# A change to a kernel

A Trainium2 kernel in Tile. Each change is traced through the code before it is run; then its result is given, and at the end why.

## The inputs

From the reference program:

~~~python
D_MODEL = 2048
BATCH = 1
SEQ = 256
DEPTH = 2
N_EVEN = (DEPTH + 1) // 2
N_ODD = DEPTH // 2
NORM_EPS = 1e-6
NEG_INF = -1e30
ROPE_THETA = 10000.0
D_FF = 4 * D_MODEL
NSA_HEADS = 8
NSA_KV_HEADS = 2
NSA_GROUP = NSA_HEADS // NSA_KV_HEADS
NSA_DH = 128
CMP_LEN = 32
CMP_STRIDE = 16
SLC_LEN = 64
SLC_TOPN = 16
WIN = 512
Q_BLOCK = 128
SLC_FORCE = 1e4
NSA_W = NSA_HEADS * NSA_DH
NSA_KV_W = NSA_KV_HEADS * NSA_DH
NSA_COLS = NSA_W + 6 * NSA_KV_W + 3 * NSA_HEADS
RW_HEADS = 16
RW_DH = 64
RW_W = RW_HEADS * RW_DH
RW_DECAY_LORA = 96
RW_A_LORA = 96
RW_G_LORA = 256
RW_LNX_EPS = 64e-5
RW_COLS = 3 * RW_W + RW_DECAY_LORA + RW_A_LORA + RW_G_LORA
LRU_W = 1024
LRU_BLOCKS = 8
LRU_BW = LRU_W // LRU_BLOCKS
CONV_W = 4
LRU_C = 8.0
HG_HEADS = 8
HG_DK = 128
HG_DV = 128
HG_KW = HG_HEADS * HG_DK
HG_VW = HG_HEADS * HG_DV
HG_CHUNK = 64
EVEN_COLS = NSA_COLS + RW_COLS
ODD_COLS = 2 * LRU_W + 2 * HG_KW + 2 * HG_VW
MIX_EVEN = NSA_W + RW_W
MIX_ODD = LRU_W + HG_VW
~~~

The reference program's inputs, by name, type and shape:

~~~text
x: float32 [1, 256, 2048]
norm_mix: float32 [2, 2048]
norm_mlp: float32 [2, 2048]
w_ff1: float32 [2, 2048, 8192]
w_ff2: float32 [2, 8192, 2048]
w_in_a: float32 [1, 2048, 6104]
w_out_a: float32 [1, 2048, 2048]
nsa_qk_gain: float32 [1, 4, 128]
nsa_cmp_w: float32 [1, 2, 32, 128, 128]
nsa_cmp_pe: float32 [1, 2, 32, 128]
rw_mu: float32 [1, 3520]
rw_w0: float32 [1, 1024]
rw_w2: float32 [1, 96, 1024]
rw_a0: float32 [1, 1024]
rw_a2: float32 [1, 96, 1024]
rw_g2: float32 [1, 256, 1024]
rw_k_k: float32 [1, 1024]
rw_k_a: float32 [1, 1024]
rw_r_k: float32 [1, 16, 64]
rw_lnx_w: float32 [1, 1024]
rw_lnx_b: float32 [1, 1024]
w_in_b: float32 [1, 2048, 6144]
w_out_b: float32 [1, 2048, 2048]
lru_conv_w: float32 [1, 4, 1024]
lru_conv_b: float32 [1, 1024]
lru_wa: float32 [1, 8, 128, 128]
lru_ba: float32 [1, 1024]
lru_wx: float32 [1, 8, 128, 128]
lru_bx: float32 [1, 1024]
lru_lambda: float32 [1, 1024]
hg_lb: float32 [2, 1024]
hg_norm: float32 [1, 1024]
~~~

## The kernel

This version passes the check below. Parts that the changes do not touch are left out, as marked.

~~~python
import math
from contextlib import ExitStack
import numpy as np
import concourse.bass as bass
import concourse.tile as tile
from concourse import mybir
from concourse._compat import with_exitstack
F32 = mybir.dt.float32
F32R = mybir.dt.float32r
U32 = mybir.dt.uint32
AF = mybir.ActivationFunctionType
ALU = mybir.AluOpType
AX = mybir.AxisListType
PSUM = bass.MemoryType.PSUM
DRAM = bass.MemoryType.DRAM
P = 128
T = 256
D = 2048
KT = D // P
NEG = -1.0e30
EPS = 1e-6
DECAY = -math.exp(-0.5)
SCALE = 128.0 ** -0.5
LN_EXP = "natural_log_exp_and_others"
_PAR = [
    ("gmix0", 16), ("gmlp0", 16), ("gmix1", 16), ("gmlp1", 16),
    ("mu", 28), ("w0", 8), ("a0", 8), ("k_k", 8), ("k_a", 8), ("r_k", 8), ("lnx_w", 8), ("lnx_b", 8),
    ("qk_gain", 4), ("pe", 64),
    ("conv_w", 32), ("conv_b", 8), ("ba", 8), ("bx", 8), ("lam", 8),
    ("lb0", 8), ("lb1", 8), ("hg_norm", 8),
]
_CON = [
    ("ident", 128), ("bones", 128), ("ones", 128), ("pair", 128),
    ("ropec", 256), ("ropes", 256), ("reset", 256), ("zd", 256), ("cadd", 32), ("cmul", 32),
    ("cropec", 32), ("cropes", 32), ("sum4", 32),
]
def _cols(spec):
    at, out = 0, {}
    for name, n in spec:
        out[name] = (at, at + n)
        at += n
    return out, at
PAR, NPAR = _cols(_PAR)
CON, NCON = _cols(_CON)
HG_LEVELS = (1, 2, 4, 8, 16, 32)
@with_exitstack
def kernel_body(
    ctx: ExitStack,
    tc: tile.TileContext,
    xT: bass.AP,
    w_in0: bass.AP,
    w_in1: bass.AP,
    w_out0: bass.AP,
    w_out1: bass.AP,
    w_ff1: bass.AP,
    w_ff2: bass.AP,
    params: bass.AP,
    consts: bass.AP,
    hgmask: bass.AP,
    rw_w2: bass.AP,
    rw_a2: bass.AP,
    rw_g2: bass.AP,
    cmp_w: bass.AP,
    lru_w: bass.AP,
    outT: bass.AP,
):
    nc = tc.nc
    V, A, M, G = nc.vector, nc.scalar, nc.tensor, nc.gpsimd
    cst = ctx.enter_context(tc.tile_pool(name="cst", bufs=1))
    wraw = ctx.enter_context(tc.tile_pool(name="wraw", bufs=4))
    wspl = ctx.enter_context(tc.tile_pool(name="wspl", bufs=2))
    big = ctx.enter_context(tc.tile_pool(name="big", bufs=4))
    ev = ctx.enter_context(tc.tile_pool(name="ev", bufs=2))
    pmm = ctx.enter_context(tc.tile_pool(name="pmm", bufs=2, space=PSUM))
    pg = ctx.enter_context(tc.tile_pool(name="pg", bufs=2, space=PSUM))
    dram = ctx.enter_context(tc.tile_pool(name="dram", bufs=1, space=DRAM))
    par = cst.tile([P, NPAR], F32, name="par")
    con = cst.tile([P, NCON], F32, name="con")
    A.preload_act_table_set(LN_EXP)
    nc.scalar.dma_start(par, params)
    def p_(name, j=None, n=1):
        a, b = PAR[name]
        return par[:, a:b] if j is None else par[:, a + j : a + j + n]
    def c_(name):
        a, b = CON[name]
        return con[:, a:b]
    ident, bones, ones = c_("ident"), c_("bones"), c_("ones")
    epst = cst.tile([P, 4], F32, name="epst")
    G.memset(epst[:, 0:1], EPS)
# ... lines 90 to 93 left out
    def bank(name, tag="ga"):
        return pg.tile([P, 512], F32, tag=tag, name=name)
    def half_of(pool, name):
        return pool.tile([P, 8, 512], F32R, tag="half", name=name)
    def operand(pool, name):
        return [t[:, k] for t in (half_of(pool, f"{name}_{h}") for h in range(2)) for k in range(8)]
    def load(src, h, name, pool=None):
        raw = (pool or wraw).tile([P, 8, P], F32, tag="raw", name=f"raw_{name}_{h}")
        nc.sync.dma_start(raw, src[:, h * 1024 : (h + 1) * 1024].rearrange("p (b c) -> p b c", c=P))
        return raw
    def split(raw, h, name):
        wh = wspl.tile([P, 8, P], F32R, tag="wh", name=f"wh_{name}_{h}")
        A.copy(wh, raw)
        wl = wspl.tile([P, 8, P], F32R, tag="wl", name=f"wl_{name}_{h}")
        V.tensor_sub(wl, raw, wh)
        return wh, wl
    def stream(src, name, pool=None):
        out = []
        for h in range(2):
            with tc.high_priority():
                out.append(split(load(src, h, name, pool if h else None), h, name))
        return out
    def behind():
        return tc.high_priority(-120)
    def mm3(ps, wh, wl, mv, first, last, folded=False):
        if folded:
            M.matmul(ps[:, :T], wh, mv[:, :T], start=first, stop=False)
            M.matmul(ps[:, :T], wh, mv[:, T:], start=False, stop=False)
        else:
            M.matmul(ps, wh, mv, start=first, stop=False)
        M.matmul(ps[:, :T], wl, mv[:, :T], start=False, stop=last)
    def narrow(name):
        ps = bank(f"nar_{name}")
        tc.keep_in_program_order(M.matmul(ps[:, 0:P], ident[0:64], ident[0:64], start=True, stop=True))
    def unit(src, mv, name, folded=False, tag=None, parts=None, pool=None, part_at=None):
        ps = bank(f"mm_{name}", tag) if tag else pmm.tile([P, 512], F32, tag="mm", name=f"mm_{name}")
        parts = parts or stream(src, name, pool)
        for k in range(KT):
            wh, wl = parts[k // 8]
            if k == part_at:
                M.matmul(ps, wh[:, k % 8], mv[k], start=False, stop=False)
                narrow(name)
                tc.keep_in_program_order(M.matmul(ps[:, :T], wl[:, k % 8], mv[k][:, :T], start=False, stop=False))
                continue
            mm3(ps, wh[:, k % 8], wl[:, k % 8], mv[k], k == 0, k == KT - 1, folded)
        return ps
    def evac(ps, name):
        t = ev.tile([P, T], F32, tag="t", name=f"t_{name}")
        s = ev.tile([P, T], F32, tag="s", name=f"s_{name}")
        with tc.high_priority():
            A.copy(t, ps[:, T:])
            V.tensor_add(s, ps[:, :T], t)
        return s
    def sigmoid(dst, src, bias=0.0):
        V.tensor_scalar(dst, src, bias, -80.0, op0=ALU.add, op1=ALU.max)
        A.activation(dst, dst, AF.Exp, scale=-1.0)
        A.activation(dst, dst, AF.Ln, bias=one_b[: dst.shape[0]])
        A.activation(dst, dst, AF.Exp, scale=-1.0)
    def act_set(name):
        return tc.keep_in_program_order(A.preload_act_table_set(name))
    def split_to(dst, src):
        A.copy(dst[:, :T], src)
        V.tensor_sub(dst[:, T:], src, dst[:, :T])
    def rsqrt_of(dst, src, scale, bias, name, pool):
        l = pool.tile([src.shape[0], src.shape[1]], F32, tag="rsl", name=f"l_{name}", bufs=2 if pool.name == "pn" else 1)
        A.activation(l, src, AF.Ln, bias=bias[: src.shape[0]], scale=scale)
        A.activation(dst, l, AF.Exp, scale=-0.5)
    def prepare(hx, j, x, gain):
        A.activation(hx[j][:, :T], x, AF.Copy, scale=p_(gain, j))
        V.scalar_tensor_tensor(hx[j][:, T:], x, p_(gain, j), hx[j][:, :T], ALU.mult, ALU.subtract)
    def square_sum(acc, j, x, name):
        if j == 0:
            A.activation(acc, x, AF.Square)
            return
        sq = ev.tile([P, T], F32, tag="sq", name=f"sq_{name}_{j}")
        A.activation(sq, x, AF.Square)
        V.tensor_add(acc, acc, sq)
    def rstd_of(acc, name):
        ps = bank(f"ms_{name}")
        M.matmul(ps[:, :T], ones, acc, start=True, stop=True)
        v = ev.tile([P, T], F32, tag="t", name=f"v_{name}")
        V.tensor_scalar(v, ps[:, :T], 1.0 / D, EPS, op0=ALU.mult, op1=ALU.add)
        r0 = ev.tile([P, T], F32, tag="s", name=f"r0_{name}")
        rsqrt_of(r0, v, 1.0, zero_b, name, ev)
        q = ev.tile([P, T], F32, tag="sq", name=f"q_{name}")
        V.tensor_mul(q, r0, r0)
        V.scalar_tensor_tensor(q, q, -0.5, v, ALU.mult, ALU.mult)
        r = ev.tile([P, T], F32, tag="rstd", name=f"rstd_{name}")
        V.scalar_tensor_tensor(r, q, 1.5, r0, ALU.add, ALU.mult)
        return r
    zer = cst.tile([P, 1], F32, name="zer")
    G.memset(zer, 0.0)
    zero_b = zer
    def norm(name):
        acc = ev.tile([P, T], F32, tag="acc", name=f"acc_{name}", bufs=1)
        hx = operand(big, f"hx_{name}")
        return acc, hx
    def touch(acc, hx, j, x, gain, name):
        prepare(hx, j, x, gain)
        square_sum(acc, j, x, name)
    def layer0_mix():
        with ExitStack() as st:
            mx = st.enter_context(tc.tile_pool(name="mx", bufs=1))
            acc, hx = norm("a0")
            rwp_d = dram.tile([P, 8, 4, 512], F32, name="rwp_d")
            pm_d = dram.tile([P, 8, 4, 2, P], F32, name="pm_d")
            wts = mx.tile([P, 8, 4], F32, name="wts", bufs=1)
            z_d = dram.tile([P, 32, 32], F32, name="z_d")
            gate = mx.tile([P, T], F32, name="gate", bufs=1)
            nb = mx.tile([P, 32, 32], F32, name="nb", bufs=1)
            yr = half_of(big, "yr")
            cw = big.tile([P, 4, 8, P], F32, tag="half", name="cw")
            def load_cw(w):
                nc.sync.dma_start(cw.rearrange("p b l e -> p b (l e)"), cmp_w[w].rearrange("b p n -> p b n"))
            with tc.tile_pool(name="pa", bufs=1) as pa:
                xi = [pa.tile([P, 8, T], F32, tag="rwp", name=f"xi_{i}", bufs=2) for i in range(2)]
                raws = []
                first = []
                with tc.high_priority(10**6):
                    for i in range(2):
                        for b in range(4):
                            nc.sync.dma_start(xi[i][:, 2 * b : 2 * b + 2], xT[:, 8 * i + 2 * b : 8 * i + 2 * b + 2])
                        raws.append(load(w_in0[0], i, "i0_0"))
                    for i in range(2):
                        raws.append(load(w_in0[1], i, "i0_1"))
                    nc.sync.dma_start(con, consts)
                    def squares(i):
                        sq = pa.tile([P, 4, T], F32, tag="pm", name=f"sq_a0_{i}", bufs=2)
                        A.activation(sq, xi[i // 2][:, 4 * (i % 2) : 4 * (i % 2) + 4], AF.Square)
                        V.tensor_add(sq[:, 0:2], sq[:, 0:2], sq[:, 2:4])
                        if i == 0:
                            V.tensor_add(acc, sq[:, 0], sq[:, 1])
                        else:
                            V.tensor_add(sq[:, 0], sq[:, 0], sq[:, 1])
                            V.tensor_add(acc, acc, sq[:, 0])
                    parts = []
                    for i in range(2):
                        for j in range(8):
                            prepare(hx, 8 * i + j, xi[i][:, j], "gmix0")
                            if j == 3:
                                parts.append(split(raws[i], i, "i0_0"))
                    first.append(unit(None, hx, "i0_0", parts=parts))
                    squares(0)
                    parts = [split(raws[2], 0, "i0_1")]
                    squares(1)
                    parts.append(split(raws[3], 1, "i0_1"))
                    first.append(unit(None, hx, "i0_1", parts=parts))
                    squares(2)
                    squares(3)
                    rstd = rstd_of(acc, "a0")
                first.append(unit(w_in0[2], hx, "i0_2", tag="ga"))
                first.append(unit(w_in0[3], hx, "i0_3", tag="gb"))
                rwkv_a(pa, gate, hx, scaled_by(rstd), rwp_d, pm_d, wts, nb, first, load_cw)
            with tc.tile_pool(name="pb", bufs=1) as pb, tc.tile_pool(name="pn", bufs=1) as pn:
                rw_solve(pb, nb, z_d)
                rwkv_b(pb, rwp_d, pm_d, z_d, wts, yr)
                kv = nsa_keys(pn, mx, hx, scaled_by(rstd), gate, cw, load_cw)
                yn = half_of(big, "yn")
                for j in range(8):
                    nsa_head(pn, mx, hx, scaled_by(rstd), kv, j, yn)
        return [t[:, k] for t in (yn, yr) for k in range(8)]
    def scaled_by(rstd, folded=False):
        def scaled(ps, out, name):
            if folded:
                with tc.high_priority():
                    V.tensor_mul(out, ps[:, :T], rstd)
            else:
                s = evac(ps, name)
                V.tensor_mul(out, s, rstd)
        return scaled
    def rwkv_a(pa, gate, hx, scaled, rwp_d, pm_d, wts, nb, first, load_cw):
        def tl(tag, shape=(P, T), bufs=1, name=None):
            return pa.tile(list(shape), F32, tag=tag, name=name or tag, bufs=bufs)
        def shifted(u, name, mu, out, rows=P):
            ub = tl("ub", (P, T + 1), 3, name=f"ub_{name}")
            G.memset(ub[:, 0:1], 0.0)
            scaled(first[u] if u < 4 else unit(w_in0[u], hx, f"i0_{u}"), ub[:, 1:], name)
            d = tl("d", bufs=2, name=f"d_{name}")
            V.tensor_sub(d[:rows], ub[:rows, 0:T], ub[:rows, 1:])
            V.scalar_tensor_tensor(out[:rows], d[:rows], p_("mu", mu)[:rows], ub[:rows, 1:], ALU.mult, ALU.add)
            return ub
        wl = tl("wl")
        ubw = shifted(0, "wl", 24, wl, 96)
        al = tl("al")
        shifted(1, "al", 25, al, 96)
        th = tl("th")
        sigmoid(gate[96:120], ubw[96:120, 1:])
        act_set("tanh_and_derivative")
        tc.keep_in_program_order(A.activation(th[:96], wl[:96], AF.Tanh))
        act_set(LN_EXP)
        sgl = tl("sgl", (P, 2, T))
# ... lines 285 to 288 left out
        for j in range(8):
            if j == 4:
                load_cw(0)
            bk_ = lambda name: bank(name, ("ga", "gb", "gc")[j % 3])
            rwp = tl("rwp", (P, 4, 512), 2, name=f"rwp_{j}")
            ar = rwp[:, :, 0:128].rearrange("p c (w t) -> p c w t", w=2)
            pm = tl("pm", (P, 4, 2, P), 2, name=f"pm_{j}")
            js = slice(j * P, (j + 1) * P)
            w2j = tl("w2j", (P, P), 2, name=f"w2_{j}")
            nc.scalar.dma_start(w2j[:96], rw_w2[:, js])
            a2j = tl("a2j", (P, P), 2, name=f"a2_{j}")
            nc.scalar.dma_start(a2j[:96], rw_a2[:, js])
            ps = bk_(f"lora_{j}")
            M.matmul(ps[:, :T], w2j[:96], th[:96], start=True, stop=True)
            sg = tl("sg", bufs=2, name=f"sg_{j}")
            sigmoid(sg, ps[:, :T], bias=p_("w0", j))
            ps2 = bk_(f"lora2_{j}")
            M.matmul(ps2[:, :T], a2j[:96], al[:96], start=True, stop=True)
            aa = tl("aa", bufs=2, name=f"aa_{j}")
            sigmoid(aa, ps2[:, :T], bias=p_("a0", j))
            cs = tl("cs", bufs=2, name=f"cs_{j}")
            V.tensor_tensor_scan(cs, c_("reset"), sg, 0.0, ALU.mult, ALU.add)
# ... lines 311 to 316 left out
            A.activation(wx, cs, AF.Exp, scale=DECAY)
            A.copy(wts[:, j], w.rearrange("p (c t) -> p c t", c=4)[:, :, 63])
            r = tl("r", bufs=2, name=f"r_{j}")
            shifted(4 + 3 * j, f"r{j}", j, r)
# ... lines 321 to 326 left out
            with behind():
# ... lines 328 to 334 left out
                rs = tl("rs", name=f"krs_{j}")
                rsqrt_of(rs, ssm, 1.0, zero_b, f"k{j}", pa)
                kkn = tl("kkn", name=f"kkn_{j}")
                V.scalar_tensor_tensor(kkn, k, p_("k_k", j), rs, ALU.mult, ALU.mult)
# ... lines 339 to 350 left out
                V.scalar_tensor_tensor(rk, r, p_("r_k", j), kf, ALU.mult, ALU.mult)
                psb = bk_(f"bon_{j}")
                M.matmul(psb[:, :T], bones, rk, start=True, stop=True)
                bv = tl("kf", name=f"bv_{j}")
                V.tensor_mul(bv, psb[:, :T], v)
                g2j = tl("g2j", (P, 2, P), 2, name=f"g2_{j}")
                nc.scalar.dma_start(g2j, rw_g2[:, :, j * P : (j + 1) * P])
                psg = bk_(f"gg_{j}")
                for i in range(2):
                    M.matmul(psg[:, :T], g2j[:, i], sgl[:, i], start=i == 0, stop=i == 1)
                pg4 = psg[:, :T].rearrange("p (c t) -> p c t", c=4)
                A.activation(rwp[:, :, 448:512], pg4, AF.Copy, scale=p_("lnx_w", j))
                V.scalar_tensor_tensor(
# ... lines 364 to 366 left out
                for c in range(4):
                    M.transpose(ptv[:, c * P : (c + 1) * P], vb[:, c * 64 : c * 64 + P], ident)
                    M.transpose(ptb[:, c * P : (c + 1) * P], bk[:, c], ident)
                A.copy(rwp[:, :, 256:384], ptv.rearrange("p (c t) -> p c t", c=4))
                A.copy(rwp[:, :, 128:256], ptb.rearrange("p (c t) -> p c t", c=4))
                pps = [bk_(f"pair_{j}_{q}") for q in range(2)]
                for c in range(4):
# ... lines 374 to 376 left out
                for q in range(2):
                    V.tensor_mul(
                        pm[:, :, q], pps[q].rearrange("p (s t) -> p s t", s=4),
                        c_("pair")[:, None, :].to_broadcast([P, 4, P]))
                G.dma_start(pm_d[:, j], pm)
                for i in range(2):
                    G.dma_start(
                        nb[i * 64 + j * 8 : i * 64 + j * 8 + 8],
                        pm_d[32 * i : 32 * i + 32, j, :, :, 32 * i : 32 * i + 32].rearrange("s c h t -> (c h) s t"))
                G.dma_start(rwp_d[:, j], rwp)
    def rw_solve(pb, nb, z_d):
        for s in range(1, 31):
            n = 31 - s
            tmp = pb.tile([P, 2, T], F32, tag="y", name=f"ztmp_{s}")
            tv = tmp.rearrange("p r t -> p (r t)")[:, : s * n].rearrange("p (r t) -> p r t", t=n)
            V.tensor_mul(
                tv, nb[:, 0:s, s : s + 1].to_broadcast([P, s, n]),
                nb[:, s : s + 1, s + 1 : 32].to_broadcast([P, s, n]))
            V.tensor_add(nb[:, 0:s, s + 1 : 32], nb[:, 0:s, s + 1 : 32], tv)
        G.memset(nb.rearrange("p r t -> p (r t)")[:, 0 : 1024 : 33], 1.0)
        G.dma_start(z_d, nb)
    def rwkv_b(pb, rwp_d, pm_d, z_d, wts, yr):
        def tl(tag, shape, bufs=1, name=None):
            return pb.tile(list(shape), F32, tag=tag, name=name or tag, bufs=bufs)
# ... lines 401 to 406 left out
        def chunk(c, b):
            inv, xv, s = inv_[b], xv_[b], s_[b]
            js = slice(4 * b, 4 * b + 4)
            n_ = f"{c}_{b}"
            inv8 = inv.rearrange("p (j q) t -> p j q t", q=2)
            for i in range(2):
                for q in range(2):
                    G.dma_start(inv8[32 * i : 32 * i + 32, :, q, 32 * i : 32 * i + 32], zv[i, c, q, :, js])
            pm = tl("pm", (P, 4, 2, P), 2, name=f"pmc_{n_}")
            G.dma_start(pm, pm_d[:, js, c])
            rw = tl("rw", (P, 4, 512), 2, name=f"rw_{n_}")
            G.dma_start(rw, rwp_d[:, js, c])
            G.memset(rw[0:64, :, 256:384], 0.0)
            pm8 = pm.rearrange("p j q t -> p (j q) t")
            zat = tl(f"zat{b}", (64, 8, 32), name=f"zat_{n_}")
            V.transpose(zat[0:32], inv[0:32, :, 0:32])
            psh = bank(f"psh_{n_}")
            for n in range(8):
                M.matmul(psh[32:64, n * 32 : (n + 1) * 32], pm8[0:32, n, 32:64], zat[0:32, n], start=True, stop=True)
            A.copy(zat[32:64].rearrange("p n t -> p (n t)"), psh[32:64, 0:256])
            yield
            psf = bank(f"psf_{n_}")
            for n in range(8):
                M.matmul(psf[0:32, n * 32 : (n + 1) * 32], zat[32:64, n], inv[32:64, n, 32:64], start=True, stop=True)
            A.copy(inv[0:32, :, 32:64], psf[0:32, 0:256].rearrange("p (n t) -> p n t", n=8))
            ac, rc, uv = rw[:, :, 0:64], rw[:, :, 64:128], rw[:, :, 256:384]
            yield
            psx = bank(f"psx_{n_}")
            for r in range(4):
                if c:
                    M.matmul(psx[0:64, r * P : (r + 1) * P], ac[:, r], s[:, r], start=True, stop=False)
                for h in range(2):
                    M.matmul(psx[0:64, r * P + h * 64 : r * P + h * 64 + 64], pm[:, r, h, 0:64],
                             uv[:, r, h * 64 : h * 64 + 64], start=c == 0, stop=c == 0 or h == 1)
            A.copy(xv[0:64].rearrange("p r t -> p (r t)"), psx[0:64])
            yield
            psu = bank(f"psu_{n_}")
            for r in range(4):
                for h in range(2):
# ... lines 446 to 458 left out
            if c < 3:
                yield
                pss = bank(f"pss_{n_}")
                for r in range(4):
                    for h in range(2):
                        M.matmul(pss[h * 64 : h * 64 + 64, r * 64 : r * 64 + 64],
                                 rw[:, r, 128 + h * 64 : 128 + h * 64 + 64], uv[:, r, h * 64 : h * 64 + 64], start=True, stop=True)
                for h in range(2):
                    hs = slice(h * 64, h * 64 + 64)
                    sd, pd = s[hs, :, h * 64 : h * 64 + 64], pss[hs, 0:T].rearrange("p (r t) -> p r t", r=4)
                    if c:
                        V.tensor_add(sd, sd, pd)
                    V.tensor_mul(sd, sd if c else pd, wts[hs, js, c : c + 1].to_broadcast([64, 4, 64]))
            yield
            pmn = bank(f"pmn_{n_}")
            M.matmul(pmn[:, 0:T], bones, y, start=True, stop=True)
            V.scalar_tensor_tensor(y, pmn[:, 0:T], -1.0 / 64, y, ALU.mult, ALU.add)
            sq = tl(f"ysq{b}", (P, T), name=f"ysq_{n_}")
            A.activation(sq, y, AF.Square)
            yield
            pvr = bank(f"pvr_{n_}")
            M.matmul(pvr[:, 0:T], bones, sq, start=True, stop=True)
            rs = tl(f"ysq{b}", (P, T), name=f"yrs_{n_}")
            rsqrt_of(rs, pvr[:, 0:T], 1.0 / 64, eps_ln, f"y{n_}", pb)
            V.tensor_mul(y, y, rs)
            y4 = y.rearrange("p (r t) -> p r t", r=4)
            V.tensor_mul(y4, y4, rw[:, :, 448:512])
            V.tensor_add(y4, y4, rw[:, :, 384:448])
            cs = slice(c * 64, c * 64 + 64)
            A.copy(yr[:, js, cs], y4)
            V.tensor_sub(yr[:, js, T + c * 64 : T + c * 64 + 64], y4, yr[:, js, cs])
        for c in range(4):
            halves = [chunk(c, b) for b in range(2)]
            while halves:
                halves = [h for h in halves if next(h, 1) is None]
    def norm_rope(u, gain, pool, out, cos, sin, tag, name):
        w = u.shape[1]
        def tl(tag):
            return pool.tile([P, w], F32, tag=tag, name=f"{tag}_{name}", bufs=2)
        sq = tl("nsq")
        A.activation(sq, u, AF.Square)
        ps = bank(f"nr_{name}", tag)
        M.matmul(ps[:, 0:w], ones, sq, start=True, stop=True)
        rs = tl("nrs")
        rsqrt_of(rs, ps[:, 0:w], 1.0 / 128, eps_n, name, pool)
        un = tl("nun")
        V.scalar_tensor_tensor(un, u, p_("qk_gain", gain), rs, ALU.mult, ALU.mult)
        V.tensor_mul(rs[64:128], un[0:64], sin[0:64])
        V.tensor_mul(rs[0:64], un[64:128], sin[64:128])
        V.tensor_mul(un, un, cos)
        if len(out.shape) == 3:
            un, rs = (t.rearrange("p (g n) -> p g n", g=out.shape[1]) for t in (un, rs))
        V.tensor_add(out, un, rs)
    def nsa_keys(pn, mx, hx, scaled, gate, cw, load_cw):
        def tl(tag, shape=(P, T), bufs=1, name=None):
            return pn.tile(list(shape), F32, tag=tag, name=name or tag, bufs=bufs)
        gt = tl("gt", (P, 2, 24))
        pgt = bank("gt", "gc")
        for i in range(2):
            M.transpose(pgt[:, 32 * i : 32 * i + 24], gate[96:120, i * P : (i + 1) * P], ident[96:120, 96:120])
        A.copy(gt, pgt[:, 0:64].rearrange("p (i n) -> p i n", i=2)[:, :, 0:24])
        kcat = tl("kcat", (P, 2, 528))
        vt = tl("vt", (P, 2, 2, 2, P))
# ... lines 522 to 526 left out
        us = [mx.tile([P, 2, 16, 16], F32, tag="cmpu", name=f"cmpu_{w}", bufs=2) for w in range(2)]
# ... lines 528 to 560 left out
        for w in range(2):
            if w == 0:
                compress(0)
            for g in range(2):
                u = mx.tile([P, T], F32, tag="nu", bufs=3, name=f"ku_{w}_{g}")
# ... lines 566 to 570 left out
            for g in range(2):
                u = mx.tile([P, T], F32, tag="nu", bufs=3, name=f"vu_{w}_{g}")
# ... lines 573 to 579 left out
    def nsa_head(pn, mx, hx, scaled, kv, h, yn):
# ... lines 581 to 583 left out
        def tl(tag, shape=(P, T), bufs=1, name=None):
            return pn.tile(list(shape), F32, tag=tag, name=f"{tag}_{h}" if name is None else name, bufs=bufs)
        u = mx.tile([P, T], F32, tag="nu", bufs=3, name=f"qu_{h}")
# ... lines 587 to 637 left out
    def layer1_mix(hx, rstd, ym):
        scaled = scaled_by(rstd)
        with ExitStack() as st:
            hp = st.enter_context(tc.tile_pool(name="hp", bufs=1))
            hgmk = hp.tile([P, 7, P], F32, name="hgmk")
            nc.scalar.dma_start(hgmk, hgmask)
            lw = hp.tile([P, 2, 8, P], F32, name="lw")
            nc.scalar.dma_start(lw, lru_w)
            prm = hp.tile([P, 8, 8], F32, name="prm")
# ... lines 647 to 677 left out
            at = [hp.tile([P, 384], F32, name=f"at{i}") for i in range(2)]
# ... lines 679 to 684 left out
    def hgrn_head(hp, h, hx, scaled, ym, hgmk, prm, at):
        gt = ("ga", "gb", "gc")[h % 3]
        def bk_(name):
            return bank(name, gt)
        def tl(tag, shape=(P, T), bufs=1, name=None):
            return hp.tile(list(shape), F32, tag=tag, name=name, bufs=bufs)
# ... lines 691 to 782 left out
    def lru_group(hp, grp, hx, scaled, ym, lw, prm):
        def tl(tag, shape=(P, T), bufs=4, name=None):
            return hp.tile(list(shape), F32, tag=tag, name=name, bufs=bufs)
        js = range(4 * grp, 4 * grp + 4)
        xc, rr, ii, tt, gate = {}, {}, {}, {}, {}
# ... lines 788 to 824 left out
        for j in js:
# ... lines 826 to 829 left out
            V.tensor_tensor_scan(xc[j], a, t, 0.0, ALU.mult, ALU.add)
            V.tensor_mul(gate[j], gate[j], xc[j])
            split_to(ym[j], gate[j])
    def out_proj(xs, w_out, ym, order, acc, hx, gain, name):
        for o, half in enumerate(order):
            for c2 in range(8):
                parts = stream(w_out[half, c2], f"{name}_{half}_{c2}")
                for x in range(2):
                    c = 2 * c2 + x
                    ps = pmm.tile([P, 512], F32, tag="mm", name=f"mm_{name}_{half}_{c}")
                    wh, wl = parts[x]
                    for k in range(8):
                        mm3(ps, wh[:, k], wl[:, k], ym[half * 8 + k], k == 0, k == 7, o == 1)
                    if o == 0:
                        s = evac(ps, f"{name}_{half}_{c}")
                        V.tensor_add(xs[:, c], xs[:, c], s)
                    else:
                        with tc.high_priority():
                            V.tensor_add(xs[:, c], xs[:, c], ps[:, :T])
                        touch(acc, hx, c, xs[:, c], gain, name)
    def mlp(layer, xs, hx, rstd, nxt, zp, zraw):
        z = {}
        def up(q):
            zq = z[q] = operand(big if q % 2 == 0 else zp, f"z_{layer}_{q}")
            for k in range(KT):
                n = f"f1_{layer}_{q}_{k}"
                s = evac(unit(w_ff1[layer, q * KT + k], hx, n, pool=zraw, part_at=4 if q == 0 and k == 1 else None), n)
                V.tensor_mul(s, s, rstd)
                V.scalar_tensor_tensor(s, s, 0.0, s, ALU.max, ALU.mult)
                split_to(zq[k], s)
        def down(q):
            for c in range(KT):
                n = f"f2_{layer}_{q}_{c}"
                s = evac(unit(w_ff2[layer, q, c], z[q], n, pool=zraw), n)
                V.tensor_add(xs[:, c], xs[:, c], s)
                if q == 3:
                    nxt(c)
# ... lines 867 to 875 left out
    xpool = ctx.enter_context(tc.tile_pool(name="xpool", bufs=1))
    xs = xpool.tile([P, KT, T], F32, name="xs")
    for i in range(4):
        nc.sync.dma_start(xs[:, 4 * i : 4 * i + 4], xT[:, 4 * i : 4 * i + 4])
    acc, hx = norm("m0")
    out_proj(xs, w_out0, ym, (1, 0), acc, hx, "gmlp0", "o0")
    rstd = rstd_of(acc, "m0")
    with tc.tile_pool(name="zp0", bufs=2) as zp, tc.tile_pool(name="zraw0", bufs=4) as zraw:
        nacc = []
        def next0(c):
            if c == 0:
                nacc.extend(norm("a1"))
            touch(nacc[0], nacc[1], c, xs[:, c], "gmix1", "a1")
        mlp(0, xs, hx, rstd, next0, zp, zraw)
    acc, hx = nacc
    rstd = rstd_of(acc, "a1")
    ym = operand(big, "ym1")
    layer1_mix(hx, rstd, ym)
    acc, hx = norm("m1")
    out_proj(xs, w_out1, ym, (1, 0), acc, hx, "gmlp1", "o1")
    rstd = rstd_of(acc, "m1")
    with tc.tile_pool(name="zp1", bufs=2) as zp, tc.tile_pool(name="zraw1", bufs=4) as zraw:
        mlp(1, xs, hx, rstd, lambda c: nc.sync.dma_start(outT[:, c], xs[:, c]), zp, zraw)
def _chunks(w):
    k, n = w.shape
    return np.ascontiguousarray(w.reshape(k // P, P, n // P, P).transpose(2, 1, 0, 3)).reshape(n // P, P, k)
def _vec(v):
    return np.asarray(v).reshape(-1, P).T
def _padded(w):
    return np.concatenate([w, np.zeros((w.shape[0], P - w.shape[1]), w.dtype)], axis=1)
def _layout(i):
    f32 = np.float32
    a = {k: np.asarray(v) for k, v in i.items()}
    out = {}
    out["xT"] = np.ascontiguousarray(a["x"][0].T.reshape(KT, P, T).transpose(1, 0, 2))
    w = a["w_in_a"][0]
    nsa, rw = w[:, :2584], w[:, 2584:]
    lora = rw[:, 3072:]
    cols = [
        _padded(np.concatenate([lora[:, 0:96], nsa[:, 2560:2584]], axis=1)),
        _padded(lora[:, 96:192]),
        lora[:, 192:448],
    ]
    cols.append(rw[:, :3072].reshape(D, 3, 8, P).transpose(0, 2, 1, 3).reshape(D, 3072))
    kv = nsa[:, 1024:2560].reshape(D, 6, 256)
    cols += [kv[:, n] for n in (0, 1, 2, 3, 4, 5)]
    cols.append(nsa[:, :1024])
    out["w_in0"] = _chunks(np.concatenate(cols, axis=1))
    w = a["w_in_b"][0]
    hg = w[:, 2048:].reshape(D, 4, 8, P).transpose(0, 2, 1, 3).reshape(D, 4096)
    lru = w[:, :2048].reshape(D, 2, 8, P)[:, ::-1].transpose(0, 2, 1, 3).reshape(D, 2048)
    out["w_in1"] = _chunks(np.concatenate([hg, lru], axis=1))
    def outp(w):
        return np.ascontiguousarray(
            w.reshape(2, 8, P, 8, 2, P).transpose(0, 3, 2, 4, 1, 5)).reshape(2, 8, P, D)
    out["w_out0"] = outp(a["w_out_a"][0])
    out["w_out1"] = outp(a["w_out_b"][0])
    out["w_ff1"] = np.stack([_chunks(a["w_ff1"][l]) for l in range(2)])
    out["w_ff2"] = np.stack([np.stack([_chunks(a["w_ff2"][l, q * D : (q + 1) * D]) for q in range(4)]) for l in range(2)])
    par = np.zeros((P, NPAR), f32)
    def put(name, m):
        s, e = PAR[name]
        assert m.shape == (P, e - s), (name, m.shape)
        par[:, s:e] = m
# ... lines 940 to 943 left out
    z32 = np.zeros((32,), f32)
    put("mu", _vec(np.concatenate([mu[:3072], mu[3072:3168], z32, mu[3168:3264], z32, mu[3264:]])))
    for n, k in (("w0", "rw_w0"), ("a0", "rw_a0"), ("k_k", "rw_k_k"), ("k_a", "rw_k_a"), ("r_k", "rw_r_k"),
                 ("lnx_w", "rw_lnx_w"), ("lnx_b", "rw_lnx_b"), ("conv_b", "lru_conv_b"), ("ba", "lru_ba"),
                 ("bx", "lru_bx"), ("lam", "lru_lambda"), ("hg_norm", "hg_norm"), ("qk_gain", "nsa_qk_gain"),
# ... lines 949 to 953 left out
    con = np.zeros((P, NCON), f32)
    def cput(name, m):
        s, e = CON[name]
        con[: m.shape[0], s:e] = m
# ... lines 958 to 963 left out
    def rope(pos):
        inv = (f32(10000.0) ** (-(np.arange(0, 128, 2, dtype=f32) / f32(128)))).astype(f32)
        ang = pos.astype(f32)[:, None] * inv[None, :]
        return np.cos(ang).astype(f32), np.sin(ang).astype(f32)
# ... lines 968 to 980 left out
    cput("cropec", np.tile(c.T, (2, 2)))
    cput("cropes", np.tile(np.concatenate([s.T, -s.T]), (1, 2)))
# ... lines 983 to 992 left out
    cw = a["nsa_cmp_w"][0].reshape(2, 4, 8, P, P).transpose(0, 1, 3, 2, 4)
# ... lines 994 to 996 left out
_INS = ["xT", "w_in0", "w_in1", "w_out0", "w_out1", "w_ff1", "w_ff2", "params", "consts", "hgmask",
        "rw_w2", "rw_a2", "rw_g2", "cmp_w", "lru_w"]
def kernel(**inputs):
# ... lines 1000 to 1004 left out
    for name in _INS:
        arr = np.ascontiguousarray(laid[name])
        arrays[f"in_{name}_dram"] = arr
        args.append(nc.dram_tensor(f"in_{name}_dram", arr.shape, mybir.dt.from_np(arr.dtype), kind="ExternalInput").ap())
    args.append(nc.dram_tensor("out_0_dram", (P, KT, T), F32, kind="ExternalOutput").ap())
# ... lines 1010 to 1015 left out
~~~

## The check

Each version is built for the chip and then run in the instruction-level simulator with its race detector on. The run must end, and the outputs must be finite and agree with the reference within bounds. A version can fail by a data race, a semaphore race, a deadlock, NaN or inf, wrong values, a read of memory that it has not written, or a refusal by the build. The simulator fills memory that was never written with NaN and refuses most reads of bytes that still belong to an earlier tile. Tile gives a tile its slot at its first write; tiles of one tag take their slots in the order in which the code first writes them, while other ready work may be reordered; a deadlock over slots is found when the kernel is built. The race detector takes semaphore waits and drains, with what follows from them, as order. Queue order serves between TensorE's matmuls and transposes, except in the row-tile case below; on another engine it does not order a compute instruction's write after an earlier compute instruction's read, whatever the distance. It also counts as data races, when nothing orders them, two engines on one PSUM bank and 32-partition quadrant, reads included; two matmuls from different row tiles of one tiling mode into one bank and quadrant; and two Pool instructions in which different Q7 cores both read or both write the same 16 partitions, the cores being counted from each operand's start partition. A wait on an engine's compute instruction covers its earlier compute instructions. Most reads of SBUF or PSUM bytes last written under another tensor's name are refused, padding included.

## Change 1, to the kernel above

~~~diff
--- before.py
+++ after.py
@@ -1,5 +1,6 @@
 import math
 from contextlib import ExitStack
+from itertools import chain
 import numpy as np
 import concourse.bass as bass
 import concourse.tile as tile
@@ -43,6 +44,7 @@
 PAR, NPAR = _cols(_PAR)
 CON, NCON = _cols(_CON)
 HG_LEVELS = (1, 2, 4, 8, 16, 32)
+NFIRST = 6
 @with_exitstack
 def kernel_body(
     ctx: ExitStack,
@@ -97,9 +99,10 @@
         return pool.tile([P, 8, 512], F32R, tag="half", name=name)
     def operand(pool, name):
         return [t[:, k] for t in (half_of(pool, f"{name}_{h}") for h in range(2)) for k in range(8)]
+    last_load = [None]
     def load(src, h, name, pool=None):
         raw = (pool or wraw).tile([P, 8, P], F32, tag="raw", name=f"raw_{name}_{h}")
-        nc.sync.dma_start(raw, src[:, h * 1024 : (h + 1) * 1024].rearrange("p (b c) -> p b c", c=P))
+        last_load[0] = nc.sync.dma_start(raw, src[:, h * 1024 : (h + 1) * 1024].rearrange("p (b c) -> p b c", c=P))
         return raw
     def split(raw, h, name):
         wh = wspl.tile([P, 8, P], F32R, tag="wh", name=f"wh_{name}_{h}")
@@ -122,19 +125,11 @@
         else:
             M.matmul(ps, wh, mv, start=first, stop=False)
         M.matmul(ps[:, :T], wl, mv[:, :T], start=False, stop=last)
-    def narrow(name):
-        ps = bank(f"nar_{name}")
-        tc.keep_in_program_order(M.matmul(ps[:, 0:P], ident[0:64], ident[0:64], start=True, stop=True))
-    def unit(src, mv, name, folded=False, tag=None, parts=None, pool=None, part_at=None):
+    def unit(src, mv, name, folded=False, tag=None, parts=None, pool=None):
         ps = bank(f"mm_{name}", tag) if tag else pmm.tile([P, 512], F32, tag="mm", name=f"mm_{name}")
         parts = parts or stream(src, name, pool)
         for k in range(KT):
             wh, wl = parts[k // 8]
-            if k == part_at:
-                M.matmul(ps, wh[:, k % 8], mv[k], start=False, stop=False)
-                narrow(name)
-                tc.keep_in_program_order(M.matmul(ps[:, :T], wl[:, k % 8], mv[k][:, :T], start=False, stop=False))
-                continue
             mm3(ps, wh[:, k % 8], wl[:, k % 8], mv[k], k == 0, k == KT - 1, folded)
         return ps
     def evac(ps, name):
@@ -168,8 +163,8 @@
         sq = ev.tile([P, T], F32, tag="sq", name=f"sq_{name}_{j}")
         A.activation(sq, x, AF.Square)
         V.tensor_add(acc, acc, sq)
-    def rstd_of(acc, name):
-        ps = bank(f"ms_{name}")
+    def rstd_of(acc, name, tag="ga"):
+        ps = bank(f"ms_{name}", tag)
         M.matmul(ps[:, :T], ones, acc, start=True, stop=True)
         v = ev.tile([P, T], F32, tag="t", name=f"v_{name}")
         V.tensor_scalar(v, ps[:, :T], 1.0 / D, EPS, op0=ALU.mult, op1=ALU.add)
@@ -204,19 +199,31 @@
             yr = half_of(big, "yr")
             cw = big.tile([P, 4, 8, P], F32, tag="half", name="cw")
             def load_cw(w):
-                nc.sync.dma_start(cw.rearrange("p b l e -> p b (l e)"), cmp_w[w].rearrange("b p n -> p b n"))
+                with tc.issue_after(last_load[0].ins):
+                    nc.sync.dma_start(cw.rearrange("p b l e -> p b (l e)"), cmp_w[w].rearrange("b p n -> p b n"))
             with tc.tile_pool(name="pa", bufs=1) as pa:
                 xi = [pa.tile([P, 8, T], F32, tag="rwp", name=f"xi_{i}", bufs=2) for i in range(2)]
+                w_k = w_in0[0:NFIRST].rearrange("n p m -> (n p m)").rearrange("(k p c) -> k p c", k=KT, p=P)
+                first = [
+                    pmm.tile([P, 512], F32, tag="mm", name=f"mm_i0_{u}") if u < 2 else bank(f"mm_i0_{u}", ("ga", "gb", "gc")[(u - 2) % 3])
+                    for u in range(NFIRST)
+                ]
+                wrm = pa.tile([P, P], F32, name="wrm")
+                V.memset(wrm, 0.0)
+                pw = bank("warm", "gc")
                 raws = []
-                first = []
+                anchor = None
                 with tc.high_priority(10**6):
-                    for i in range(2):
-                        for b in range(4):
-                            nc.sync.dma_start(xi[i][:, 2 * b : 2 * b + 2], xT[:, 8 * i + 2 * b : 8 * i + 2 * b + 2])
-                        raws.append(load(w_in0[0], i, "i0_0"))
-                    for i in range(2):
-                        raws.append(load(w_in0[1], i, "i0_1"))
-                    nc.sync.dma_start(con, consts)
+                    for k in range(KT):
+                        if k % 2 == 0:
+                            nc.sync.dma_start(xi[k // 8][:, k % 8 : k % 8 + 2], xT[:, k : k + 2])
+                        raw = wraw.tile([P, 8, P], F32, tag="raw", name=f"raw_i0_f{k}")
+                        nc.sync.dma_start(raw[:, :NFIRST], w_k[k].rearrange("p (b c) -> p b c", c=P))
+                        raws.append(raw)
+                        if k == 9:
+                            nc.sync.dma_start(con, consts)
+                    for i in range(16):
+                        M.matmul(pw[:, :P], wrm, wrm, start=True, stop=True)
                     def squares(i):
                         sq = pa.tile([P, 4, T], F32, tag="pm", name=f"sq_a0_{i}", bufs=2)
                         A.activation(sq, xi[i // 2][:, 4 * (i % 2) : 4 * (i % 2) + 4], AF.Square)
@@ -226,24 +233,20 @@
                         else:
                             V.tensor_add(sq[:, 0], sq[:, 0], sq[:, 1])
                             V.tensor_add(acc, acc, sq[:, 0])
-                    parts = []
-                    for i in range(2):
-                        for j in range(8):
-                            prepare(hx, 8 * i + j, xi[i][:, j], "gmix0")
-                            if j == 3:
-                                parts.append(split(raws[i], i, "i0_0"))
-                    first.append(unit(None, hx, "i0_0", parts=parts))
-                    squares(0)
-                    parts = [split(raws[2], 0, "i0_1")]
-                    squares(1)
-                    parts.append(split(raws[3], 1, "i0_1"))
-                    first.append(unit(None, hx, "i0_1", parts=parts))
-                    squares(2)
-                    squares(3)
-                    rstd = rstd_of(acc, "a0")
-                first.append(unit(w_in0[2], hx, "i0_2", tag="ga"))
-                first.append(unit(w_in0[3], hx, "i0_3", tag="gb"))
-                rwkv_a(pa, gate, hx, scaled_by(rstd), rwp_d, pm_d, wts, nb, first, load_cw)
+                    for k in range(KT):
+                        prepare(hx, k, xi[k // 8][:, k % 8], "gmix0")
+                        wh = wspl.tile([P, 8, P], F32R, tag="wh", name=f"wh_i0_f{k}")
+                        ins = A.copy(wh[:, :NFIRST], raws[k][:, :NFIRST])
+                        anchor = anchor or ins.ins
+                        wl = wspl.tile([P, 8, P], F32R, tag="wl", name=f"wl_i0_f{k}")
+                        V.tensor_sub(wl[:, :NFIRST], raws[k][:, :NFIRST], wh[:, :NFIRST])
+                        for u in range(NFIRST):
+                            mm3(first[u], wh[:, u], wl[:, u], hx[k], k == 0, k == KT - 1)
+                        if k % 4 == 3:
+                            squares(k // 4)
+                    rstd = rstd_of(acc, "a0", "gc")
+                first.append(unit(w_in0[NFIRST], hx, f"i0_{NFIRST}", tag="gb"))
+                rwkv_a(pa, gate, hx, scaled_by(rstd), rwp_d, pm_d, wts, nb, first, load_cw, anchor)
             with tc.tile_pool(name="pb", bufs=1) as pb, tc.tile_pool(name="pn", bufs=1) as pn:
                 rw_solve(pb, nb, z_d)
                 rwkv_b(pb, rwp_d, pm_d, z_d, wts, yr)
@@ -261,13 +264,13 @@
                 s = evac(ps, name)
                 V.tensor_mul(out, s, rstd)
         return scaled
-    def rwkv_a(pa, gate, hx, scaled, rwp_d, pm_d, wts, nb, first, load_cw):
+    def rwkv_a(pa, gate, hx, scaled, rwp_d, pm_d, wts, nb, first, load_cw, anchor):
         def tl(tag, shape=(P, T), bufs=1, name=None):
             return pa.tile(list(shape), F32, tag=tag, name=name or tag, bufs=bufs)
         def shifted(u, name, mu, out, rows=P):
             ub = tl("ub", (P, T + 1), 3, name=f"ub_{name}")
             G.memset(ub[:, 0:1], 0.0)
-            scaled(first[u] if u < 4 else unit(w_in0[u], hx, f"i0_{u}"), ub[:, 1:], name)
+            scaled(first[u] if u < len(first) else unit(w_in0[u], hx, f"i0_{u}"), ub[:, 1:], name)
             d = tl("d", bufs=2, name=f"d_{name}")
             V.tensor_sub(d[:rows], ub[:rows, 0:T], ub[:rows, 1:])
             V.scalar_tensor_tensor(out[:rows], d[:rows], p_("mu", mu)[:rows], ub[:rows, 1:], ALU.mult, ALU.add)
@@ -295,9 +298,10 @@
             pm = tl("pm", (P, 4, 2, P), 2, name=f"pm_{j}")
             js = slice(j * P, (j + 1) * P)
             w2j = tl("w2j", (P, P), 2, name=f"w2_{j}")
-            nc.scalar.dma_start(w2j[:96], rw_w2[:, js])
             a2j = tl("a2j", (P, P), 2, name=f"a2_{j}")
-            nc.scalar.dma_start(a2j[:96], rw_a2[:, js])
+            with tc.issue_after(anchor):
+                nc.scalar.dma_start(w2j[:96], rw_w2[:, js])
+                nc.scalar.dma_start(a2j[:96], rw_a2[:, js])
             ps = bk_(f"lora_{j}")
             M.matmul(ps[:, :T], w2j[:96], th[:96], start=True, stop=True)
             sg = tl("sg", bufs=2, name=f"sg_{j}")
@@ -354,7 +358,8 @@
                 bv = tl("kf", name=f"bv_{j}")
                 V.tensor_mul(bv, psb[:, :T], v)
                 g2j = tl("g2j", (P, 2, P), 2, name=f"g2_{j}")
-                nc.scalar.dma_start(g2j, rw_g2[:, :, j * P : (j + 1) * P])
+                with tc.issue_after(anchor):
+                    nc.scalar.dma_start(g2j, rw_g2[:, :, j * P : (j + 1) * P])
                 psg = bk_(f"gg_{j}")
                 for i in range(2):
                     M.matmul(psg[:, :T], g2j[:, i], sgl[:, i], start=i == 0, stop=i == 1)
@@ -414,8 +419,10 @@
                     G.dma_start(inv8[32 * i : 32 * i + 32, :, q, 32 * i : 32 * i + 32], zv[i, c, q, :, js])
             pm = tl("pm", (P, 4, 2, P), 2, name=f"pmc_{n_}")
             G.dma_start(pm, pm_d[:, js, c])
-            rw = tl("rw", (P, 4, 512), 2, name=f"rw_{n_}")
-            G.dma_start(rw, rwp_d[:, js, c])
+            rw = tl("rw", (P, 4, 384), 2, name=f"rw_{n_}")
+            G.dma_start(rw, rwp_d[:, js, c, 0:384])
+            gb = tl("gb", (P, 4, 128), 2, name=f"gb_{n_}")
+            G.dma_start(gb, rwp_d[:, js, c, 384:512])
             G.memset(rw[0:64, :, 256:384], 0.0)
             pm8 = pm.rearrange("p j q t -> p (j q) t")
             zat = tl(f"zat{b}", (64, 8, 32), name=f"zat_{n_}")
@@ -482,15 +489,16 @@
             rsqrt_of(rs, pvr[:, 0:T], 1.0 / 64, eps_ln, f"y{n_}", pb)
             V.tensor_mul(y, y, rs)
             y4 = y.rearrange("p (r t) -> p r t", r=4)
-            V.tensor_mul(y4, y4, rw[:, :, 448:512])
-            V.tensor_add(y4, y4, rw[:, :, 384:448])
+            V.tensor_mul(y4, y4, gb[:, :, 64:128])
+            V.tensor_add(y4, y4, gb[:, :, 0:64])
             cs = slice(c * 64, c * 64 + 64)
             A.copy(yr[:, js, cs], y4)
             V.tensor_sub(yr[:, js, T + c * 64 : T + c * 64 + 64], y4, yr[:, js, cs])
-        for c in range(4):
-            halves = [chunk(c, b) for b in range(2)]
-            while halves:
-                halves = [h for h in halves if next(h, 1) is None]
+        halves = [chain.from_iterable(map(chunk, range(4), [b] * 4)) for b in range(2)]
+        for _ in range(4):
+            next(halves[0])
+        while halves:
+            halves = [h for h in halves if next(h, 1) is None]
     def norm_rope(u, gain, pool, out, cos, sin, tag, name):
         w = u.shape[1]
         def tl(tag):
@@ -853,7 +861,7 @@
             zq = z[q] = operand(big if q % 2 == 0 else zp, f"z_{layer}_{q}")
             for k in range(KT):
                 n = f"f1_{layer}_{q}_{k}"
-                s = evac(unit(w_ff1[layer, q * KT + k], hx, n, pool=zraw, part_at=4 if q == 0 and k == 1 else None), n)
+                s = evac(unit(w_ff1[layer, q * KT + k], hx, n, pool=zraw), n)
                 V.tensor_mul(s, s, rstd)
                 V.scalar_tensor_tensor(s, s, 0.0, s, ALU.max, ALU.mult)
                 split_to(zq[k], s)
@@ -920,7 +928,10 @@
     kv = nsa[:, 1024:2560].reshape(D, 6, 256)
     cols += [kv[:, n] for n in (0, 1, 2, 3, 4, 5)]
     cols.append(nsa[:, :1024])
-    out["w_in0"] = _chunks(np.concatenate(cols, axis=1))
+    cols = np.concatenate(cols, axis=1)
+    w_in0 = _chunks(cols)
+    w_in0[:NFIRST] = cols[:, : NFIRST * P].reshape(NFIRST, P, D)
+    out["w_in0"] = w_in0
     w = a["w_in_b"][0]
     hg = w[:, 2048:].reshape(D, 4, 8, P).transpose(0, 2, 1, 3).reshape(D, 4096)
     lru = w[:, :2048].reshape(D, 2, 8, P)[:, ::-1].transpose(0, 2, 1, 3).reshape(D, 2048)
~~~

### Trace

1. The hunks, in order.
- An `itertools.chain` import and `NFIRST = 6`.
- `last_load` records the most recent sync DMA of `load`.
- `narrow` and the `part_at` branch of `unit` go, as does the `part_at` argument in `mlp`.
- `rstd_of` takes a bank tag.
- `load_cw` is put under `tc.issue_after(last_load[0].ins)`.
- The opening of `layer0_mix`: six accumulators (mm, mm, ga, gb, gc, ga), `wrm`, a `warm` bank in gc, sixteen k-major weight loads, one k loop.
- `shifted` tests `u < len(first)`; `rwkv_a` takes `anchor`.
- The w2, a2 and g2 loads go under `issue_after(anchor)`.
- In `chunk`, `rw` narrows to 384 columns and a new `gb` takes the last 128.
- The chunk driver becomes two chains, half 0 four steps ahead.
- `_layout` stores the first six chunks of `w_in0` in another order.

2. Host layout against the device view. The host writes `cols[:, : NFIRST * P].reshape(NFIRST, P, D)`. That is 2048 rows of 768 in row order, so element (d, n) lies at d*768 + n. The device flattens six chunks (6*128*2048 = 1572864) and views them as `(k p c)` with k=16, p=128, so c = 768 and d = k*128 + p. For k=0, p=5 it is row 5; for k=9, p=0 row 1152; for k=15, p=127 row 2047. Then `"p (b c) -> p b c"` gives b = unit, c = column in the unit, so `wh[:, u]` is K-tile k of unit u. Under `_chunks` the old tile at `[:, k]` of chunk u was the same block. `_chunks` reshapes a fresh array, so the assignment is possible. Chunks 6 and up keep the old layout and go through `unit`. The values agree.

3. Do the accumulation groups interfere? Six groups are open together, each in its own bank: `first` puts u=0,1 in the two mm slots, u=2,5 in ga, u=3 in gb, u=4 in gc. The Trainium skill's PSUM page says a first matmul clears the written bits of a whole bank over its quadrants, so two open groups in one bank that both start on the same quadrants would break; none share one here. For k=0, `mm3(..., k == 0, k == KT - 1)` starts over 512 columns, then adds `wl` over columns 0:256; k=15 stops. The sum holds the same products as the removed `unit` calls. Every matmul is K=128 from row 0, so no two row tiles meet.

4. The PSUM slots. Tag gc in code order: `warm` (sixteen matmuls), `mm_i0_4`, `ms_a0`. `warm` has no reader, but it is free once its matmuls are done, so `ms_a0` follows it there. Tag gb: `mm_i0_3`, `mm_i0_6`, two slots. Tag ga: `mm_i0_2`, `mm_i0_5`. `wrm` is zeroed by `V.memset(wrm, 0.0)` before its reads.

5. Could ga deadlock in `rwkv_a`? For j=0, `bk_` is ga: `lora_0`, then `lora2_0`, both written before the reader of `first[5]` in the code. `lora_0` takes the slot of `mm_i0_2`, provided unit 2 is consumed in lines 285 to 288, which are left out; `sgl` with two halves is declared just there. `lora2_0` takes the slot of `lora_0` once `V.tensor_scalar(dst, src, bias...)` of the sigmoid has read it. If it waited for `mm_i0_5` instead, that bank's readers are `evac`'s `A.copy` and `V.tensor_add`, which need only t and s slots, neither fed by `lora2_0`. No cycle forms either way. The printed `shifted(4 + 3 * j, ...)` for r takes unit 4 at j=0; the k and v calls are in left-out lines. At j=1 the r call is unit 7, which is at least `len(first)` = 7 and calls `unit`.

6. SBUF slots in the opening loop. `wraw` has four raw slots. The DMA for k=4 waits for raw 0, released by `A.copy(wh...)` and `V.tensor_sub(wl...)`. `wspl` has two slots per tag: wh for k=2 waits for wh of k=0, released by six units' matmuls, which need `hx[0]`, from `xi` and `par`. `par` comes on the scalar queue, with no issue edge. Nothing in this chain reads `con`, loaded after k=9; its first reader is `ones` in `rstd_of`, after k=15. The chain runs backwards in k only, so it ends. At k=15 the last slots free the same way.

7. Reads of unwritten bytes. `raw[:, :NFIRST]` is written and only `[:, :NFIRST]` read; likewise wh and wl, with u at most 5. `xi` pairs are loaded at even k before `prepare` of k and k+1. `squares(k // 4)` at k=3 reads xi columns 0 to 3, at k=11 columns 0 to 3 of the second tile, at k=15 columns 4 to 7: all loaded. `acc` is written by i=0 first.

8. `issue_after`. `anchor` is the k=0 `A.copy` on ScalarE, and the loads under it are `nc.scalar.dma_start`, the same engine and later in the code, so the edge points backwards. Their data waits are still Tile's. For `load_cw`, the first call is at j=4, when `last_load` has been set by the stream of unit 6 at the latest; the recorded load is always earlier on the sync engine. `cw` takes the third `half` slot, after two of hx and before `yr`, so no slot wait can close a loop through the edge.

9. The `rw` split. The DRAM row is 512 wide; `rw` takes 0:384 and `gb` takes 384:512. The last two uses map 448:512 to `gb[:, :, 64:128]` and 384:448 to `gb[:, :, 0:64]`, matching the writes of `rwp`. Bytes: rw loses 4*128*4 = 2048 per buffer and gb adds 2048, each with two buffers, so the pool is unchanged. Lines 446 to 458 are left out; whether they name rw above 384 cannot be seen. The printed operands `ac`, `rc`, `uv` and 128:256 all lie below 384. Only `wrm` grows `pa`, by 512 bytes.

10. The skewed chunks. `[b] * 4` is evaluated inside each list iteration, so `b` is bound correctly. `next(halves[0])` four times puts half 0 past its fourth yield of chunk 0. Chunk 0 prints at least six yields: after zat, inv and xv, under `c < 3`, before `pmn`, before `pvr`. So the four calls cannot exhaust the chain. The bare yields return None; an ended chain returns 1 and drops out.

11. Slots under the skew. Does half 0 entering chunk 1 need a third rw? `rw_1_0` is written after every access of `rw_0_0` in the code, while only `rw_0_1` is live: two slots suffice. The same holds for pm and gb, through c=3, where half 1 finishes alone. The printed banks psh, psf, psx, pss, pmn and pvr are each written and read between two yields; psu's reader is in left-out lines. `zat{b}`, `ysq{b}`, `inv_[b]`, `xv_[b]` and `s_[b]` are per half, and `js` keeps the `yr` writes apart. The lag adds no cross-half data dependence.

12. Which waits go with the removed blocks? `narrow` wrote a bank nobody read, with `keep_in_program_order` on two matmuls. At q=0, k=1 of `up`, K-tile 4 now goes through `mm3` with `first` False and `stop` False: the same two products into the same bank. The old opening's `split` calls are replaced by steps 6 and 7.

13. Weighing. No fault was found. The riskiest new access is `lora2_0` wanting a ga bank while `mm_i0_5` is unread; it closes on `V.tensor_scalar(dst, src, bias, -80.0, ...)`, which frees `lora_0`, with `evac` freeing `mm_i0_5` independently. What remains open is the left-out lines of `chunk` and `rwkv_a`, and the space of `pa`. The forecast is a pass.

Verdict before the run: it passes the check (chance of passing: 84 in 100).

### Result

The version passed the check. It also gave the right result on a Trainium2 chip.

## Why change 1 passed

A near version read memory that it had not written, or went out of bounds:

~~~text
RuntimeError: Attempt to read data for sbuf tensor yr_101 (id: 16) accessed memory that's uninitialized
~~~

From that version to this one:

~~~diff
--- before.py
+++ after.py
@@ -495,5 +495,5 @@
             A.copy(yr[:, js, cs], y4)
             V.tensor_sub(yr[:, js, T + c * 64 : T + c * 64 + 64], y4, yr[:, js, cs])
-        halves = [chain.from_iterable(chunk(c, b) for c in range(4)) for b in range(2)]
+        halves = [chain.from_iterable(map(chunk, range(4), [b] * 4)) for b in range(2)]
         for _ in range(4):
             next(halves[0])
~~~

The place most easily broken is the rewritten chunk driver. The old loop built `halves = [chunk(c, b) for b in range(2)]`, calling `chunk` at once with each `b`. The change wants two lazy chains, one per half, so `b` must be fixed before the chain runs.

`map(chunk, range(4), [b] * 4)` does that: `[b] * 4` is evaluated inside each turn of the list comprehension, giving four 0s for the first chain and four 1s for the second.

The near version wrote `chunk(c, b) for c in range(4)`. A generator expression looks up the free name `b` only when it is advanced, after the list comprehension has ended with `b` at 1. This is a rule of Python, which the code shows. Both chains would then run `chunk(c, 1)`, with `js = slice(4 * b, 4 * b + 4)` equal to 4:8, so `yr[:, 0:4]` is never written. `layer0_mix` returns `yr` as operand tiles, and `out_proj` reads it with order `(1, 0)`, the `yr` half first. The message says `yr_101` was read uninitialized; that the reader is this `out_proj` matmul is likely, as the message names only the tensor.

In the passing version halves 0 and 1 write 0:4 and 4:8 over four chunks of 64 columns, high and low parts, covering all 512.

The trace in hindsight. The forecast was right. Step 10 decided it: it saw that `[b] * 4` binds `b` in each list turn, the very line the near version lacked. One phrase there is false: "puts half 0 past its fourth yield". Four `next` calls leave it suspended at the fourth yield; its count of at least six yields is right. Step 13 named `lora2_0` as the riskiest access, though the binding was the spot that broke nearby. The result settles the doubts over `pa` space, unseen `rw` uses in `chunk`, and the ga order. Steps 5, 9 and 11 rested partly on left-out lines.

To carry over. When per-half generators are made lazy and chained, check when each loop variable is looked up: a free name inside a nested generator expression takes its last value, so one half's output may never be written.
